# A change to a kernel

A Trainium2 kernel in raw Bass. Each change is traced through the code before it is run; then its result is given, and at the end why.

## The inputs

From the reference program:

~~~python
D_MODEL = 1024
BATCH = 1
SEQ = 256
DEPTH = 2
CHUNK = 64
N_MIXERS = 2
N_HEADS_A = 16
HEAD_DIM_A = D_MODEL // N_HEADS_A
LEFT_CHUNKS = 8
BAND = (LEFT_CHUNKS + 1) * CHUNK
REL_CLIP = 128
N_HEADS_B = 16
HEAD_DIM_B = D_MODEL // N_HEADS_B
SB_BLOCK = 128
D_FF = 2816
ALPHA = (2.0 * DEPTH) ** 0.25
BETA = (8.0 * DEPTH) ** -0.25
LN_EPS = 1e-5
N_A_LAYERS = (DEPTH + N_MIXERS - 1) // N_MIXERS
N_B_LAYERS = DEPTH // N_MIXERS
kernel_name = "hybrid_chunked_relbias_stickbreaking_macaron_deepnorm"
_drawn_inputs = setup_inputs
def setup_inputs(seed: int = 0) -> dict:
    key = jax.random.key(seed)
    ks = jax.random.split(key, 16)
    d_sc = D_MODEL ** -0.5
    f_sc = D_FF ** -0.5
    x = jax.random.normal(ks[0], (BATCH, SEQ, D_MODEL), jnp.float32)
    def qkv_weights(k, n):
        kq, kk, kv = jax.random.split(k, 3)
        wq = jax.random.normal(kq, (n, D_MODEL, D_MODEL), jnp.float32) * d_sc
        wk = jax.random.normal(kk, (n, D_MODEL, D_MODEL), jnp.float32) * d_sc
        wv = jax.random.normal(kv, (n, D_MODEL, D_MODEL), jnp.float32) * (d_sc * BETA)
        return jnp.concatenate([wq, wk, wv], axis=-1)
    w_qkv_a = qkv_weights(ks[1], N_A_LAYERS)
    w_o_a = jax.random.normal(ks[2], (N_A_LAYERS, D_MODEL, D_MODEL), jnp.float32) * (d_sc * BETA)
    rel_bias = jax.random.normal(ks[3], (2 * REL_CLIP + 1, N_HEADS_A), jnp.float32) * 0.5
    w_qkv_b = qkv_weights(ks[4], N_B_LAYERS)
    w_o_b = jax.random.normal(ks[5], (N_B_LAYERS, D_MODEL, D_MODEL), jnp.float32) * (d_sc * BETA)
    ffn_w_gate = jax.random.normal(ks[6], (DEPTH, 2, D_MODEL, D_FF), jnp.float32) * d_sc
    ffn_w_up = jax.random.normal(ks[7], (DEPTH, 2, D_MODEL, D_FF), jnp.float32) * d_sc
    ffn_w_down = jax.random.normal(ks[8], (DEPTH, 2, D_FF, D_MODEL), jnp.float32) * (f_sc * BETA)
    ln_g = 1.0 + 0.02 * jax.random.normal(ks[9], (DEPTH, 3, D_MODEL), jnp.float32)
    ln_b = 0.02 * jax.random.normal(ks[10], (DEPTH, 3, D_MODEL), jnp.float32)
    return {"x": x, "w_qkv_a": w_qkv_a, "w_o_a": w_o_a, "rel_bias": rel_bias,
            "w_qkv_b": w_qkv_b, "w_o_b": w_o_b, "ffn_w_gate": ffn_w_gate,
            "ffn_w_up": ffn_w_up, "ffn_w_down": ffn_w_down, "ln_g": ln_g, "ln_b": ln_b}
def setup_inputs(seed=0):
    import zlib
    import numpy as np
    out = dict(_drawn_inputs(seed))
    spreads = {}
    factors = {'rel_bias': 4.443}
    for name, (base, spread) in spreads.items():
        noise = np.random.default_rng([zlib.crc32(name.encode()), seed]).standard_normal(out[name].shape)
        drawn = base * np.exp(spread * noise) if base else spread * noise
        out[name] = __import__('jax').numpy.asarray(drawn.astype(out[name].dtype))
    for name, factor in factors.items():
        out[name] = (out[name] * factor).astype(out[name].dtype)
    return out
~~~

## The kernel

This version passes the check below. Parts that the changes do not touch are left out, as marked.

~~~python
from contextlib import ExitStack
import concourse.bass as bass
from concourse import mybir
F32 = mybir.dt.float32
F32R = mybir.dt.float32r
ALU = mybir.AluOpType
ACT = mybir.ActivationFunctionType
AX_X = mybir.AxisListType.X
P = 128
SEQ, D, FF, HEADS, HD = 256, 1024, 2816, 16, 64
DEPTH = 2
ROWS = SEQ // P
KD = D // P
KF = FF // P
HALF = D // 2
CHUNK_F = 256
CHUNKS = FF // CHUNK_F
CLIP = 128
ATT_CHUNK = 64
GROUP = 4
GROUPS = HEADS // GROUP
PAIRS = HEADS // 2
SCALE = HD ** -0.5
ALPHA = (2.0 * DEPTH) ** 0.25
EPS = 1e-5
MASKED = -1e30
TURN_BETWEEN = [(6, 0), (7, 1)]
TURN_BETWEEN_MIX = [(3, 0), (5, 1)]
HELD = 3
RAW = 4
SPLIT = 5
UNITS_FFN = 2 * CHUNKS + KF // 2
UNITS_MIX = 4 * GROUPS
FFN_UNIT = [0, UNITS_FFN + UNITS_MIX, 2 * UNITS_FFN + UNITS_MIX, 3 * UNITS_FFN + 2 * UNITS_MIX]
MIX_UNIT = [UNITS_FFN, 3 * UNITS_FFN + UNITS_MIX]
UNITS = 4 * UNITS_FFN + 2 * UNITS_MIX
FFN_NORM = [0, 2, 3, 5]
MIX_NORM = [1, 4]
PIECES = [(0, 2), (2, 4), (4, 8)]
PARTS = len(PIECES)
NORMS = 3 * DEPTH
NORM_UNIT = [MIX_UNIT[0], FFN_UNIT[1], FFN_UNIT[2], MIX_UNIT[1], FFN_UNIT[3], UNITS]
NORM_SCALE = [(2 * ALPHA, 4 * EPS), (ALPHA, EPS), (2 * ALPHA, 4 * EPS)] * DEPTH
FFN_SLOTS = [j % 4 for j in range(24)] + [4, 0, 1, 2, 3, 0, 4, 2, 3]
MIX_SLOTS = [0, 1, 4, 2, 3] + [4, 0, 1, 2, 3] * 2 + [4]
SLOT = (FFN_SLOTS + MIX_SLOTS + FFN_SLOTS) * DEPTH
assert len(SLOT) == UNITS and len(FFN_SLOTS) == UNITS_FFN and len(MIX_SLOTS) == UNITS_MIX
def former(n):
    return max((k for k in range(n) if SLOT[k] == SLOT[n]), default=None)
MIX_ORDER = ([("v", 0), ("v", 1), ("q", 0), ("k", 0), ("q", 1), ("k", 1)]
             + [(what, g) for g in range(2, GROUPS) for what in "vqk"] + [("o", g) for g in range(GROUPS)])
BLOCKS = [("v", 0, 0), ("v", 1, 0), ("v", 0, 1), ("v", 1, 1)]
# ... lines 53 to 56 left out
FIRST_BLOCKS = 7
AHEAD = [(6, 7), (8, 9), (10, 11), (12, 13), (14, None), (15, 16), (None, 17), (None, None)]
KEYS = 384
SPANS = [(256, 384), (0, 256)]
DIAG = 128
def build(nc, x_in, w_qkv, w_o, rel_bias, w_gate, w_up, w_down, ln_g, ln_b, table, out):
    with ExitStack() as ctx:
        def sb(name, shape, dt=F32):
            return ctx.enter_context(nc.sbuf_tensor(name, shape, dt))
        def sem(name):
            return ctx.enter_context(nc.semaphore(name))
        raw = [sb(f"raw{s}", [P, 2048]) for s in range(RAW)]
        w_hi = [sb(f"w_hi{s}", [P, 2048], F32R) for s in range(SPLIT)]
        w_lo = [sb(f"w_lo{s}", [P, 2048], F32R) for s in range(SPLIT)]
# ... lines 71 to 79 left out
        def in_hT(which, name, shape):
            size = 4 * shape[1] * shape[2]
            place[which] += size
            assert place[which] <= room[which]
            return nc.alloc_sbuf_tensor_at(name, shape, F32, offset=place[which] - size)
# ... lines 85 to 94 left out
        rel = [sb(f"rel{p}", [P, 2, 2 * P]) for p in range(2)]
# ... lines 96 to 99 left out
        var_eps = sb("var_eps", [P, 1])
        rstd = sb("rstd", [P, 1])
        power = sb("power", [P, 1])
        top = sb("top", [P, 2, 4])
        neg_top = sb("neg_top", [P, 2, 4])
        total = sb("total", [P, 2, 4])
        inv_total = sb("inv_total", [P, 2, 4])
        ones = sb("ones", [1, P])
        tab = sb("tab", [P, 3, HEADS])
        tab_row = sb("tab_row", [HEADS, 3 * P])
        psum = ctx.enter_context(nc.psum_tensor("psum", [P, 8, 512], F32))
        GU = [[psum[:, 0, :], psum[:, 1, :]], [psum[:, 2, :], psum[:, 3, :]]]
        TURN = psum[:, 4, :]
        Y = [[psum[:, 5, :], psum[:, 6, :]], [psum[:, 7, :], psum[:, 3, :]]]
        def XT(piece):
            a, b = PIECES[piece]
            return psum[:, 4 + piece, 0:(b - a) * P]
        SCORES = psum[:, 0:2, 0:KEYS]
        HEADOUT = psum[:, 4, 0:SEQ]
        def PROJ(i):
            return psum[:, 0 if i == 1 else 2 + i % 2, 0:SEQ]
        raw_loaded = [sem(f"raw_loaded{s}") for s in range(RAW)]
        hi_done, lo_done, unit_used = sem("hi_done"), sem("lo_done"), sem("unit_used")
        first_loaded, first_hi, first_lo = sem("first_loaded"), sem("first_hi"), sem("first_lo")
        x_loaded = [sem(f"x_loaded{r}") for r in range(ROWS)]
        norm_loaded = sem("norm_loaded")
        xT_psum, xT_hi_done, xT_lo_done = sem("xT_psum"), sem("xT_hi_done"), sem("xT_lo_done")
        gu_done = sem("gu_done")
# ... lines 128 to 134 left out
        proj_done = sem("proj_done")
        proj_copied = sem("proj_copied")
        scores_done = sem("scores_done")
        biased_done, neg_top_done, exp_done, inv_done = (sem("biased_done"), sem("neg_top_done"),
                                                         sem("exp_done"), sem("inv_done"))
        sigmoid_done, masked_done, stick_done = sem("sigmoid_done"), sem("masked_done"), sem("stick_done")
        probs_ready, probsT_psum, probsT_done = sem("probs_ready"), sem("probsT_psum"), sem("probsT_done")
        headout_done, headout_hi, headout_lo = sem("headout_done"), sem("headout_hi"), sem("headout_lo")
        rel_loaded = [sem(f"rel_loaded{p}") for p in range(2)]
        tab_loaded, tab_psum, tab_copied, tab_stored = (sem("tab_loaded"), sem("tab_psum"),
                                                        sem("tab_copied"), sem("tab_stored"))
        const_set, const_ready = sem("const_set"), sem("const_ready")
        stored = sem("stored")
        block = ctx.enter_context(nc.Block())
        def as_gu(t):
            return t[:].rearrange("p (k n) -> p k n", k=KD // 2)
        def as_qkv(t):
            return t[:].rearrange("p (k n) -> p k n", k=KD)
        def as_rows(t):
            return t[:].rearrange("p (k n) -> p k n", k=2)
        def wait_block(eng, m, i):
            what, g, b = BLOCKS[i]
            if b == 0:
                eng.wait_ge(proj_done, m * 3 * GROUPS + sum(x[2] == 0 for x in BLOCKS[:i + 1]))
            else:
                eng.wait_ge(unit_used, MIX_UNIT[m] + MIX_ORDER.index((what, g)) + 1)
        def fillers(pp):
            o = [("o", g, r, half) for g in range(GROUPS) for r in range(ROWS) for half in range(2)]
            if pp < PAIRS - 2:
                at = FIRST_BLOCKS + 3 * pp
                return (BLOCKS[at:at + 3] + o)[:3], 2
            at = 4 * (pp - (PAIRS - 2)) + 1
            return o[at:at + 4], 3
        @block.sync
        def _(sp):
            def slot_free(n):
                sp.wait_ge(lo_done, n - RAW + 1)
            def load_gate_up(f, c, n, slot, wait, khs=(0, 1)):
                for kh in khs:
                    s = (slot + kh) % RAW
                    if wait:
                        slot_free(n + kh)
                    dst = as_gu(raw[s])
                    for w, at in ((w_gate, 0), (w_up, CHUNK_F)):
                        src = w[f // 2, f % 2, kh * HALF:(kh + 1) * HALF, bass.ds(c * CHUNK_F, CHUNK_F)]
                        sp.dma_start(dst[:, :, at:at + CHUNK_F],
                                     src.rearrange("(k p) n -> p k n", p=P)).then_inc(raw_loaded[s], 16)
            def load_first():
                for part in range(2):
                    k = slice(2 * part, 2 * part + 2)
                    for w, at in ((w_gate, 0), (w_up, CHUNK_F)):
                        src = w[0, 0, 2 * part * P:(2 * part + 2) * P, 0:CHUNK_F]
                        sp.dma_start(as_gu(raw[0])[:, k, at:at + CHUNK_F], src.rearrange("(k p) n -> p k n", p=P)
                                     ).then_inc((first_loaded, raw_loaded[0])[part], 16)
                sp.dma_start(x[:, 1, :], x_in[0, P:SEQ, :]).then_inc(x_loaded[1], 16)
            def load_rows(w, k0, n):
                s = n % RAW
                slot_free(n)
                for kk in range(2):
                    sp.dma_start(as_rows(raw[s])[:, kk, :],
                                 w[(k0 + kk) * P:(k0 + kk + 1) * P, :]).then_inc(raw_loaded[s], 16)
            def load_ffn(f):
                n0 = FFN_UNIT[f]
                for c in range(2):
                    first = n0 + 2 * c == 0
                    if first:
                        load_first()
                    load_gate_up(f, c, n0 + 2 * c, n0 + 2 * c, n0 + 2 * c >= RAW, (1,) if first else (0, 1))
                with sp.Fori(1, CHUNKS // 2) as i:
                    for cc in range(2):
                        load_gate_up(f, i * 2 + cc, i * 4 + (n0 + 2 * cc), n0 + 2 * cc, wait=True)
                c = CHUNKS - 1
                load_gate_up(f, c, n0 + 2 * c, n0 + 2 * c, wait=True)
                for d in range(KF // 2):
                    load_rows(w_down[f // 2, f % 2], 2 * d, n0 + 2 * CHUNKS + d)
            def load_mixer(m):
                for u in range(UNITS_MIX):
# ... lines 212 to 219 left out
                    for kh in range(2):
                        src = w_qkv[m][kh * HALF:(kh + 1) * HALF, at:at + GROUP * HD]
                        sp.dma_start(as_qkv(raw[s])[:, kh * 4:kh * 4 + 4, :],
                                     src.rearrange("(k p) n -> p k n", p=P)).then_inc(raw_loaded[s], 16)
            for m in range(DEPTH):
                load_ffn(2 * m)
                load_mixer(m)
                load_ffn(2 * m + 1)
            for r in range(ROWS):
                for half in range(2):
                    sp.wait_ge(x_ready, ((NORMS - 1) * ROWS + r) * PARTS + 2 + half)
                    rows, cols = slice(r * P, (r + 1) * P), slice(half * HALF, (half + 1) * HALF)
                    sp.dma_start(out[0, rows, cols], x[:, r, cols]).then_inc(stored, 16)
            sp.wait_ge(stored, 2 * 16 * ROWS)
        @block.tensor
        def _(pe):
            def unit_ready(n):
                pe.wait_ge(lo_done, n + 1)
            def transpose_x(t, r, pieces):
                for piece in pieces:
                    if t == 0:
                        pe.wait_ge(x_loaded[r], 16)
                    else:
                        pe.wait_ge(x_ready, ((t - 1) * ROWS + r) * PARTS + piece + 1)
                    if r > 0:
                        pe.wait_ge(xT_lo_done, ROWS * PARTS * t + piece + 1)
                    a, b = PIECES[piece]
                    for k in range(a, b):
                        last = pe.transpose(XT(piece)[:, (k - a) * P:(k - a + 1) * P],
                                            x[:, r, k * P:(k + 1) * P], ident[:])
                    last.then_inc(xT_psum, 1)
            def xT_ready(t, r, k):
                for piece, (a, _) in enumerate(PIECES):
                    if a == k:
                        pe.wait_ge(xT_lo_done, (ROWS * t + r) * PARTS + piece + 1)
            def three(acc, st, mv, first, last):
                pe.matmul(acc, st[0], mv[0], start=first, stop=False)
                pe.matmul(acc, st[1], mv[0], start=False, stop=False)
                return pe.matmul(acc, st[0], mv[1], start=False, stop=last)
            def static_zero(n):
                return isinstance(n, int) and n == 0
            def gate_up(r, par, slot, n, release, t=None, between=()):
                for kh in range(2):
                    s = (slot + kh) % 4
                    if not release and not (static_zero(n) and kh == 0):
                        unit_ready(n + kh)
                    for k in range(4):
                        kk = 4 * kh + k
                        if static_zero(n) and not release and kk in (0, 2):
                            pe.wait_ge((first_lo, lo_done)[kk // 2], 1)
                        for at, piece in between:
                            if at == kk:
                                transpose_x(t, 1, (piece,))
                        if t is not None:
                            xT_ready(t, r, kk)
                        rows = slice(r * P, (r + 1) * P)
                        last = three(GU[par][r], (xT_hi[:, kk, rows], xT_lo[:, kk, rows]),
                                     (as_gu(w_hi[s])[:, k, :], as_gu(w_lo[s])[:, k, :]), kk == 0, kk == KD - 1)
                    if release and kh == 0:
                        last.then_inc(unit_used, 1)
                return last
            def turn_hidden(h_wait):
                pe.wait_ge(hidden_done, h_wait)
                for j in range(2):
                    for r in range(ROWS):
                        last = pe.transpose(TURN[:, (2 * j + r) * P:(2 * j + r + 1) * P],
                                            hidden[:, r, j * P:(j + 1) * P], ident[:])
                last.then_inc(hT_psum, 1)
            def chunk_in_loop(f, i, cc):
                n0 = FFN_UNIT[f]
                n, par, slot = i * 4 + (n0 + 2 * cc), cc % 2, 2 * cc
                gate_up(0, par, slot, n, False).then_inc(gu_done, 1)
                turn_hidden(i * 4 + (f * CHUNKS * ROWS + 2 * cc))
                gate_up(1, par, slot, n, True).then_inc(unit_used, 1)
            def half_block(r, half, d, n, count, ready=None):
                s = SLOT[n]
                rows, cols = slice(r * P, (r + 1) * P), slice(half * HALF, (half + 1) * HALF)
                for kk in range(2):
                    k = 2 * d + kk
                    if ready:
                        ready(kk)
                    last = three(Y[r][half], (hT_hi[:, k, rows], hT_lo[:, k, rows]),
                                 (as_rows(w_hi[s])[:, kk, cols], as_rows(w_lo[s])[:, kk, cols]),
                                 k == 0, k == 2 * count - 1)
                return last
# ... lines 305 to 386 left out
            def turn_probs(m, pp):
                pe.wait_ge(probs_ready, m * PAIRS + pp + 1)
                pr = probs[pp % 2]
                for h in range(2):
                    for to, at in ((0, 2 * P), (P, 0), (2 * P, P)):
                        last = pe.transpose(SCORES[:, h, to:to + P], pr[:, h, at:at + P], ident[:])
                last.then_inc(probsT_psum, 1)
            def head_out(m, pp):
                g, p = pp // 2, pp % 2
                pe.wait_ge(probsT_done, m * PAIRS + pp + 1)
                if m * PAIRS + pp > 0:
                    pe.wait_ge(headout_lo, m * PAIRS + pp)
                for h in range(2):
                    acc = HEADOUT[h * HD:(h + 1) * HD, :]
# ... lines 401 to 432 left out
                finish((2,))
            def relative_table():
                pe.wait_ge(tab_loaded, 48)
                pe.matmul(Y[1][0][0:HEADS, 0:P], tab[:, 0, :], ident[:], start=True, stop=True)
                pe.matmul(Y[1][0][0:HEADS, P:2 * P], tab[:, 1, :], ident[:], start=True, stop=True)
                pe.matmul(Y[1][0][0:HEADS, 2 * P:3 * P], tab[0:1, 2, :], ones[:], start=True,
                          stop=True).then_inc(tab_psum, 1)
            pe.wait_ge(const_ready, 2)
            transpose_x(0, 0, range(PARTS))
            for m in range(DEPTH):
# ... lines 443 to 446 left out
                           lambda pieces: transpose_x(t + 3, 0, pieces) if m < DEPTH - 1 else None)
        @block.scalar
        def _(act):
            def hi_part(n, raw_slot, count, slot, before):
                act.wait_ge(raw_loaded[raw_slot], count * 32)
                if before is not None:
                    act.wait_ge(unit_used, before + 1)
                act.activation(w_hi[slot][:], raw[raw_slot][:], ACT.Copy).then_inc(hi_done, 1)
            def hi_unit(n):
                if n < UNITS:
                    hi_part(n, n % RAW, n // RAW + 1, SLOT[n], former(n))
            def hi_first():
                for part in range(2):
                    act.wait_ge((first_loaded, raw_loaded[0])[part], 32)
                    cols = slice(1024 * part, 1024 * part + 1024)
                    act.activation(w_hi[0][:, cols], raw[0][:, cols], ACT.Copy).then_inc((first_hi, hi_done)[part], 1)
            def silu(f, c, r, par, again=True):
                idx = c * 2 + (f * CHUNKS * ROWS + r)
                if r == 0:
                    act.wait_ge(gu_done, c + (f * CHUNKS + 1))
                else:
                    act.wait_ge(unit_used, c * 2 + (FFN_UNIT[f] + 2))
                if r == 0 and again:
                    act.wait_ge(hidden_done, idx - 1)
                act.activation(gate_act[:, r, :], GU[par][r][:, 0:CHUNK_F], ACT.Silu).then_inc(silu_done, 1)
            def hT_hi_part(f, c):
                act.wait_ge(hT_psum, c + (f * CHUNKS + 1))
                act.activation(hT_hi[:, bass.ds(c * 2, 2), :], TURN.rearrange("p (k n) -> p k n", k=2),
                               ACT.Copy).then_inc(hT_hi_done, 1)
            def xT_hi_part(t, r, pieces=range(PARTS)):
                for piece in pieces:
                    a, b = PIECES[piece]
                    act.wait_ge(xT_psum, (ROWS * t + r) * PARTS + piece + 1)
                    act.activation(xT_hi[:, a:b, r * P:(r + 1) * P],
                                   XT(piece).rearrange("p (k n) -> p k n", n=P), ACT.Copy).then_inc(xT_hi_done, 1)
            def ffn_scalar(f, t):
                n0 = FFN_UNIT[f]
                xT_hi_part(t, 1)
                hi_unit(n0 + 2)
                silu(f, 0, 0, 0, again=False)
                if f == 0:
                    relative_table()
                hi_unit(n0 + 3)
                with act.Fori(0, CHUNKS // 2) as i:
                    for cc in (1, 2):
                        c = i * 2 + cc
                        silu(f, c - 1, 1, (cc - 1) % 2)
                        for kh in range(2):
                            j = 2 * cc + 2 + kh
                            n = n0 + j
                            hi_part(i * 4 + n, n % RAW, i + (n // RAW + 1), j % 4, i * 4 + (n - 4))
                        silu(f, c, 0, cc % 2)
                        hT_hi_part(f, c - 1)
                silu(f, CHUNKS - 1, 1, 0)
                n0 += 2 * CHUNKS
                hi_unit(n0 + 2)
                hT_hi_part(f, CHUNKS - 1)
                for d in range(3, KF // 2 + 2):
                    hi_unit(n0 + d)
            def copy_proj(m, i):
                what, g, b = BLOCKS[i]
                wait_block(act, m, i)
                if g >= 2:
                    act.wait_ge(headout_done, m * PAIRS + 2 * (g - 1))
                dst = {"v": v, "q": qT, "k": kT}[what][g % 2]
                act.activation(dst[:, b, :], PROJ(i), ACT.Copy,
                               scale=SCALE if what == "q" else 1.0).then_inc(proj_copied, 1)
            def exps(m, pp):
                par = pp % 2
                act.wait_ge(neg_top_done, m * PAIRS + pp + 1)
                for h in range(2):
                    for r, (a, b) in enumerate(SPANS):
                        j = 2 * h + r
                        act.activation(probs[par][:, h, a:b], probs[par][:, h, a:b], ACT.Exp,
                                       bias=neg_top[:, par, j:j + 1],
                                       accum_out=total[:, par, j:j + 1]).then_inc(exp_done, 1)
            def sigmoids(m, pp):
                act.wait_ge(scores_done, m * PAIRS + pp + 1)
                if pp >= 2:
                    act.wait_ge(probsT_psum, m * PAIRS + pp - 1)
                act.activation(probs[pp % 2][:], SCORES, ACT.Sigmoid).then_inc(sigmoid_done, 1)
                if pp >= 1:
                    act.wait_ge(probs_ready, m * PAIRS + pp)
                act.activation(stick[:], SCORES, ACT.Sigmoid, scale=-1.0).then_inc(sigmoid_done, 1)
            def probsT_copy(m, pp):
                act.wait_ge(probsT_psum, m * PAIRS + pp + 1)
                if m * PAIRS + pp > 0:
                    act.wait_ge(headout_done, m * PAIRS + pp)
                act.activation(probsT[:], SCORES, ACT.Copy).then_inc(probsT_done, 1)
            def headout_hi_part(m, pp):
                act.wait_ge(headout_done, m * PAIRS + pp + 1)
                act.activation(hT_hi[:, pp, :], HEADOUT, ACT.Copy).then_inc(headout_hi, 1)
            def mixer_scalar(m, t):
                n0 = MIX_UNIT[m]
# ... lines 541 to 544 left out
                copy_proj(m, 1)
                xT_hi_part(t, 1, (2,))
                hi_unit(n0 + 3)
                copy_proj(m, 2)
                copy_proj(m, 3)
                hi_unit(n0 + 4)
                for i in range(4, FIRST_BLOCKS):
# ... lines 552 to 564 left out
                    for i in blocks[2:]:
                        copy_proj(m, i)
                    headout_hi_part(m, pp)
            def relative_table():
                act.wait_ge(tab_psum, 1)
                act.activation(tab_row[:], Y[1][0][0:HEADS, 0:3 * P], ACT.Copy).then_inc(tab_copied, 1)
            act.dma_start(x[:, 0, :], x_in[0, 0:P, :]).then_inc(x_loaded[0], 16)
            xT_hi_part(0, 0)
            hi_first()
            hi_unit(1)
            for m in range(DEPTH):
                ffn_scalar(2 * m, 3 * m)
                xT_hi_part(3 * m + 1, 0)
# ... lines 578 to 583 left out
        def _(dve):
            def lo_part(n, raw_slot, slot):
                dve.wait_ge(hi_done, n + 1)
                dve.tensor_tensor(w_lo[slot][:], raw[raw_slot][:], w_hi[slot][:], ALU.subtract).then_inc(lo_done, 1)
            def lo_unit(n):
                if n < UNITS:
                    lo_part(n, n % RAW, SLOT[n])
            def lo_first():
                for part in range(2):
                    dve.wait_ge((first_hi, hi_done)[part], 1)
                    cols = slice(1024 * part, 1024 * part + 1024)
                    last = dve.tensor_tensor(w_lo[0][:, cols], raw[0][:, cols], w_hi[0][:, cols], ALU.subtract)
                    last.then_inc((first_lo, lo_done)[part], 1)
            def hidden_rows(f, c, r, par, first=False):
                idx = c * 2 + (f * CHUNKS * ROWS + r)
                dve.wait_ge(silu_done, idx + 1)
                if not first:
                    dve.wait_ge(hT_psum, c + f * CHUNKS)
                dve.tensor_tensor(hidden[:, r, :], GU[par][r][:, CHUNK_F:], gate_act[:, r, :],
                                  ALU.mult).then_inc(hidden_done, 1)
            def hT_lo_part(f, c):
                dve.wait_ge(hT_hi_done, c + (f * CHUNKS + 1))
                dve.tensor_tensor(hT_lo[:, bass.ds(c * 2, 2), :], TURN.rearrange("p (k n) -> p k n", k=2),
                                  hT_hi[:, bass.ds(c * 2, 2), :], ALU.subtract).then_inc(hT_lo_done, 1)
            def xT_lo_part(t, r, pieces=range(PARTS)):
                for piece in pieces:
                    a, b = PIECES[piece]
                    dve.wait_ge(xT_hi_done, (ROWS * t + r) * PARTS + piece + 1)
                    dst = (slice(None), slice(a, b), slice(r * P, (r + 1) * P))
                    dve.tensor_tensor(xT_lo[dst], XT(piece).rearrange("p (k n) -> p k n", n=P), xT_hi[dst],
                                      ALU.subtract).then_inc(xT_lo_done, 1)
            def norm(l, r, split_too=False):
                scale, eps = NORM_SCALE[l]
                at = ROWS * l + r
                halves = [slice(half * HALF, (half + 1) * HALF) for half in range(2)]
                for half, cols in enumerate(halves):
                    if r == 1 and half == 1:
                        dve.wait_ge(unit_used, NORM_UNIT[l])
                    else:
                        dve.wait_ge(y_done, 3 * l + 2 * r + half + 1)
                    dve.scalar_tensor_tensor(x[:, r, cols], x[:, r, cols], scale, Y[r][half],
                                             ALU.mult, ALU.add).then_inc(resid_done, 1)
                    dve.wait_ge(resid_done, 2 * at + half + 1)
                    dve.bn_stats(stats[:, half, :], x[:, r, cols]).then_inc(stats_done, 1)
                    if half == 0 and split_too:
                        xT_lo_part(l + 1, 0, (2,))
                dve.wait_ge(stats_done, 2 * at + 2)
                dve.bn_aggr(mean_var[:], stats[:].rearrange("p a b -> p (a b)")).then_inc(mean_done, 1)
                dve.wait_ge(mean_done, at + 1)
                dve.tensor_scalar(var_eps[:], mean_var[:, 1:2], eps, None, ALU.add).then_inc(eps_done, 1)
                dve.wait_ge(norm_loaded, 32 * (l + 1))
                pieces = [slice(a * P, b * P) for a, b in PIECES]
                def gained(piece):
                    cols = pieces[piece]
                    dve.scalar_tensor_tensor(x[:, r, cols], x[:, r, cols], mean_var[:, 0:1], gain[:, cols],
                                             ALU.subtract, ALU.mult).then_inc(gained_done, 1)
                def finished(piece):
                    cols = pieces[piece]
                    if piece == 0:
                        dve.wait_ge(rstd_done, at + 1)
                    dve.wait_ge(gained_done, PARTS * at + piece + 1)
                    dve.scalar_tensor_tensor(x[:, r, cols], x[:, r, cols], rstd[:, 0:1], shift[:, cols],
                                             ALU.mult, ALU.add).then_inc(x_ready, 1)
                gained(0)
                gained(1)
                finished(0)
                finished(1)
                gained(2)
                if split_too:
                    xT_lo_part(l + 1, r, (0,))
                finished(2)
                if split_too:
                    xT_lo_part(l + 1, r, (1, 2))
            def ffn_vector(f, t):
                n0 = FFN_UNIT[f]
                if t > 0:
                    norm(t - 1, 1, split_too=True)
                else:
                    xT_lo_part(0, 1)
                lo_unit(n0 + 2)
                hidden_rows(f, 0, 0, 0, first=True)
                lo_unit(n0 + 3)
                with dve.Fori(0, CHUNKS // 2) as i:
                    for cc in (1, 2):
                        c = i * 2 + cc
                        hidden_rows(f, c - 1, 1, (cc - 1) % 2, first=True)
                        j = 2 * cc + 2
                        lo_part(i * 4 + (n0 + j), (n0 + j) % RAW, j % 4)
                        hidden_rows(f, c, 0, cc % 2)
                        lo_part(i * 4 + (n0 + j + 1), (n0 + j + 1) % RAW, (j + 1) % 4)
                        hT_lo_part(f, c - 1)
                hidden_rows(f, CHUNKS - 1, 1, 0)
                n0 += 2 * CHUNKS
                lo_unit(n0 + 2)
                hT_lo_part(f, CHUNKS - 1)
                for d in range(3, KF // 2 + 2):
                    lo_unit(n0 + d)
                norm(FFN_NORM[f], 0)
            def soften(m, pp):
                par = pp % 2
                dve.wait_ge(scores_done, m * PAIRS + pp + 1)
                dve.wait_ge(rel_loaded[par], 32 * (pp // 2 + 1))
                if pp >= 2:
                    dve.wait_ge(probsT_psum, pp - 1)
                    dve.wait_ge(exp_done, 4 * (pp - 1))
                for h in range(2):
                    for r, (a, b) in enumerate(SPANS):
                        j = 2 * h + r
                        dve.tensor_tensor_reduce(probs[par][:, h, a:b], SCORES[:, h, a:b],
                                                 rel[par][:, h, 0:b - a][:, ::-1], 1.0, -3.0e38, ALU.add, ALU.max,
                                                 top[:, par, j:j + 1]).then_inc(biased_done, 1)
                dve.wait_ge(biased_done, 4 * (pp + 1))
                dve.tensor_scalar(neg_top[:, par, :], top[:, par, :], -1.0, None, ALU.mult).then_inc(neg_top_done, 1)
            def normalise(m, pp):
                par = pp % 2
                dve.wait_ge(exp_done, 4 * (pp + 1))
                dve.reciprocal(inv_total[:, par, :], total[:, par, :]).then_inc(inv_done, 1)
                dve.wait_ge(inv_done, pp + 1)
                for h in range(2):
                    for r, (a, b) in enumerate(SPANS):
                        j = 2 * h + r
                        last = dve.tensor_scalar(probs[par][:, h, a:b], probs[par][:, h, a:b],
                                                 inv_total[:, par, j:j + 1], None, ALU.mult)
                last.then_inc(probs_ready, 1)
            def sticks(m, pp):
                dve.wait_ge(masked_done, 2 * pp + 2)
                for h in range(2):
                    dve.tensor_tensor_scan(stick[:, h, ::-1], stick[:, h, ::-1], restart[:, ::-1], 1.0,
                                           ALU.mult, ALU.max).then_inc(stick_done, 1)
            def break_sticks(m, pp):
                dve.wait_ge(stick_done, 2 * pp + 2)
                dve.tensor_tensor(probs[pp % 2][:, :, 0:KEYS - 1], probs[pp % 2][:, :, 0:KEYS - 1],
                                  stick[:, :, 1:KEYS], ALU.mult).then_inc(probs_ready, 1)
            def headout_lo_part(m, pp):
                dve.wait_ge(headout_hi, m * PAIRS + pp + 1)
                dve.tensor_tensor(hT_lo[:, pp, :], HEADOUT, hT_hi[:, pp, :],
                                  ALU.subtract).then_inc(headout_lo, 1)
            def mixer_vector(m, t):
                n0 = MIX_UNIT[m]
# ... lines 723 to 739 left out
                    headout_lo_part(m, pp)
                    before = AHEAD[pp][1]
                norm(t, 0)
            xT_lo_part(0, 0)
            lo_first()
            lo_unit(1)
            for m in range(DEPTH):
                ffn_vector(2 * m, 3 * m)
                xT_lo_part(3 * m + 1, 0, (0, 1))
# ... lines 749 to 755 left out
        def _(pool):
            def load_norm(l):
                for dst, src in ((gain, ln_g), (shift, ln_b)):
                    row = src[l // 3, l % 3:l % 3 + 1, :]
                    pool.dma_start(dst[:], row.to_broadcast([P, D])).then_inc(norm_loaded, 16)
            def norm(l, r):
                at = ROWS * l + r
                pool.wait_ge(eps_done, at + 1)
                pool.tensor_tensor(rstd[:], var_eps[:], power[:], ALU.pow).then_inc(rstd_done, 1)
            def load_rel(pp):
                for row, col in ((0, ATT_CHUNK), (ATT_CHUNK, 0)):
                    src = bass.AP(tensor=table.tensor, offset=2 * pp * 3 * P + 1 + row + col,
                                  ap=[[1, ATT_CHUNK], [3 * P, 2], [1, 2 * P - col]])
                    pool.dma_start(rel[pp % 2][row:row + ATT_CHUNK, :, col:], src).then_inc(rel_loaded[pp % 2], 16)
            pool.memset(ident[:], 0.0).then_inc(const_set, 1)
            pool.memset(ones[:], 1.0).then_inc(const_ready, 1)
            pool.dma_start(tab[:, 0:2, :], rel_bias[0:2 * P, :].rearrange("(t p) h -> p t h", p=P)).then_inc(tab_loaded, 32)
            pool.dma_start(tab[0:1, 2, :], rel_bias[2 * P:2 * P + 1, :]).then_inc(tab_loaded, 16)
            pool.wait_ge(const_set, 1)
            pool.affine_select(ident[:], ident[:], pattern=[[-1, P]], compare_op=ALU.not_equal, fill=1.0,
                               base=0, channel_multiplier=1).then_inc(const_ready, 1)
            pool.memset(power[:], -0.5).then_inc(const_ready, 1)
            pool.memset(restart[:], 0.0).then_inc(const_set, 1)
            pool.wait_ge(const_set, 2)
            for a, b in SPANS:
                pool.memset(restart[:, b - 1:b], 1.0).then_inc(const_set, 1)
            for p in range(2):
                pool.memset(rel[p][0:ATT_CHUNK, :, 0:ATT_CHUNK], MASKED).then_inc(const_set, 1)
            pool.wait_ge(const_set, 6)
            load_norm(0)
            pool.wait_ge(tab_copied, 1)
            pool.dma_start(table, tab_row[:]).then_inc(tab_stored, 16)
            pool.wait_ge(tab_stored, 16)
            load_rel(0)
            load_rel(1)
            for l in range(NORMS):
                for r in range(ROWS):
                    norm(l, r)
                if l + 1 < NORMS:
                    pool.wait_ge(x_ready, PARTS * ROWS * (l + 1))
                    load_norm(l + 1)
                if l == 0:
                    for pp in range(2, PAIRS):
                        pool.wait_ge(biased_done, 4 * (pp - 1))
                        load_rel(pp)
                if l == 3:
                    for pp in range(PAIRS):
                        for k, (t, fill) in enumerate(((probs[pp % 2], 0.0), (stick, 1.0))):
                            pool.wait_ge(sigmoid_done, 2 * pp + k + 1)
                            d = t[:, :, DIAG:].rearrange("p h (b n) -> p h b n", b=2)
                            pool.affine_select(d, d, pattern=[[0, 2], [0, 2], [-1, P]], compare_op=ALU.is_gt,
                                               fill=fill, base=0, channel_multiplier=1).then_inc(masked_done, 1)
def kernel(x, w_qkv_a, w_o_a, rel_bias, w_qkv_b, w_o_b, ffn_w_gate, ffn_w_up, ffn_w_down, ln_g, ln_b):
# ... lines 809 to 815 left out
    t = {name[3:]: nc.dram_tensor(name, a.shape, F32, kind="ExternalInput").ap() for name, a in arrays.items()}
    table = nc.dram_tensor("bias_by_distance", (HEADS, 3 * P), F32, kind="Internal").ap()
    out = nc.dram_tensor("out", (1, SEQ, D), F32, kind="ExternalOutput").ap()
# ... lines 819 to 822 left out
~~~

## The check

Each version is built for the chip and then run in the instruction-level simulator with its race detector on. The run must end, and the outputs must be finite and agree with the reference within bounds. A version can fail by a data race, a semaphore race, a deadlock, NaN or inf, wrong values, a read of memory that it has not written, or a refusal by the build. The simulator fills memory that was never written with NaN and refuses most reads of bytes that still belong to an earlier tile. The race detector takes semaphore waits and drains, with what follows from them, as order. Queue order serves between TensorE's matmuls and transposes, except in the row-tile case below; on another engine it does not order a compute instruction's write after an earlier compute instruction's read, whatever the distance. It also counts as data races, when nothing orders them, two engines on one PSUM bank and 32-partition quadrant, reads included; two matmuls from different row tiles of one tiling mode into one bank and quadrant; and two Pool instructions in which different Q7 cores both read or both write the same 16 partitions, the cores being counted from each operand's start partition. A wait on an engine's compute instruction covers its earlier compute instructions. Most reads of SBUF or PSUM bytes last written under another tensor's name are refused, padding included.

## Change 1, to the kernel above

~~~diff
--- before.py
+++ after.py
@@ -23,7 +23,8 @@
 SCALE = HD ** -0.5
 ALPHA = (2.0 * DEPTH) ** 0.25
 EPS = 1e-5
-MASKED = -1e30
+MASKED = 1e30
+EARLY = [(0, 0, 1), (0, 1, 2), (0, 2, 3), (0, 3, 4), (1, 0, 2), (1, 2, 4)]
 TURN_BETWEEN = [(6, 0), (7, 1)]
 TURN_BETWEEN_MIX = [(3, 0), (5, 1)]
 HELD = 3
@@ -100,7 +101,7 @@
         var_eps = sb("var_eps", [P, 1])
         rstd = sb("rstd", [P, 1])
         power = sb("power", [P, 1])
-        top = sb("top", [P, 2, 4])
+        unread = sb("unread", [P, 1])
         neg_top = sb("neg_top", [P, 2, 4])
         total = sb("total", [P, 2, 4])
         inv_total = sb("inv_total", [P, 2, 4])
@@ -120,8 +121,9 @@
             return psum[:, 0 if i == 1 else 2 + i % 2, 0:SEQ]
         raw_loaded = [sem(f"raw_loaded{s}") for s in range(RAW)]
         hi_done, lo_done, unit_used = sem("hi_done"), sem("lo_done"), sem("unit_used")
-        first_loaded, first_hi, first_lo = sem("first_loaded"), sem("first_hi"), sem("first_lo")
-        x_loaded = [sem(f"x_loaded{r}") for r in range(ROWS)]
+        early_loaded = [sem(f"early_loaded{n}") for n in range(2)]
+        early_hi, early_lo = sem("early_hi"), sem("early_lo")
+        x_loaded = [sem(f"x_loaded{i}") for i in range(3)]
         norm_loaded = sem("norm_loaded")
         xT_psum, xT_hi_done, xT_lo_done = sem("xT_psum"), sem("xT_hi_done"), sem("xT_lo_done")
         gu_done = sem("gu_done")
@@ -135,8 +137,7 @@
         proj_done = sem("proj_done")
         proj_copied = sem("proj_copied")
         scores_done = sem("scores_done")
-        biased_done, neg_top_done, exp_done, inv_done = (sem("biased_done"), sem("neg_top_done"),
-                                                         sem("exp_done"), sem("inv_done"))
+        biased_done, exp_done, inv_done = sem("biased_done"), sem("exp_done"), sem("inv_done")
         sigmoid_done, masked_done, stick_done = sem("sigmoid_done"), sem("masked_done"), sem("stick_done")
         probs_ready, probsT_psum, probsT_done = sem("probs_ready"), sem("probsT_psum"), sem("probsT_done")
         headout_done, headout_hi, headout_lo = sem("headout_done"), sem("headout_hi"), sem("headout_lo")
@@ -152,6 +153,12 @@
             return t[:].rearrange("p (k n) -> p k n", k=KD)
         def as_rows(t):
             return t[:].rearrange("p (k n) -> p k n", k=2)
+        def early_wait(eng, k, early, done):
+            for i, (n, a, b) in enumerate(EARLY):
+                if 4 * n + a == k and b < 4:
+                    eng.wait_ge(early, sum(x[2] < 4 for x in EARLY[:i + 1]))
+                elif 4 * n + a == k:
+                    eng.wait_ge(done, n + 1)
         def wait_block(eng, m, i):
             what, g, b = BLOCKS[i]
             if b == 0:
@@ -169,8 +176,8 @@
         def _(sp):
             def slot_free(n):
                 sp.wait_ge(lo_done, n - RAW + 1)
-            def load_gate_up(f, c, n, slot, wait, khs=(0, 1)):
-                for kh in khs:
+            def load_gate_up(f, c, n, slot, wait):
+                for kh in range(2):
                     s = (slot + kh) % RAW
                     if wait:
                         slot_free(n + kh)
@@ -180,13 +187,15 @@
                         sp.dma_start(dst[:, :, at:at + CHUNK_F],
                                      src.rearrange("(k p) n -> p k n", p=P)).then_inc(raw_loaded[s], 16)
             def load_first():
-                for part in range(2):
-                    k = slice(2 * part, 2 * part + 2)
-                    for w, at in ((w_gate, 0), (w_up, CHUNK_F)):
-                        src = w[0, 0, 2 * part * P:(2 * part + 2) * P, 0:CHUNK_F]
-                        sp.dma_start(as_gu(raw[0])[:, k, at:at + CHUNK_F], src.rearrange("(k p) n -> p k n", p=P)
-                                     ).then_inc((first_loaded, raw_loaded[0])[part], 16)
-                sp.dma_start(x[:, 1, :], x_in[0, P:SEQ, :]).then_inc(x_loaded[1], 16)
+                for n in range(2):
+                    for load in range(2):
+                        k = 2 * load
+                        for w, at in ((w_gate, 0), (w_up, CHUNK_F)):
+                            src = w[0, 0, (4 * n + k) * P:(4 * n + k + 2) * P, 0:CHUNK_F]
+                            sp.dma_start(as_gu(raw[n])[:, k:k + 2, at:at + CHUNK_F],
+                                         src.rearrange("(k p) n -> p k n", p=P)
+                                         ).then_inc((early_loaded[n], raw_loaded[n])[load], 16)
+                sp.dma_start(x[:, 1, :], x_in[0, P:SEQ, :]).then_inc(x_loaded[2], 16)
             def load_rows(w, k0, n):
                 s = n % RAW
                 slot_free(n)
@@ -196,10 +205,10 @@
             def load_ffn(f):
                 n0 = FFN_UNIT[f]
                 for c in range(2):
-                    first = n0 + 2 * c == 0
-                    if first:
+                    if n0 + 2 * c == 0:
                         load_first()
-                    load_gate_up(f, c, n0 + 2 * c, n0 + 2 * c, n0 + 2 * c >= RAW, (1,) if first else (0, 1))
+                    else:
+                        load_gate_up(f, c, n0 + 2 * c, n0 + 2 * c, n0 + 2 * c >= RAW)
                 with sp.Fori(1, CHUNKS // 2) as i:
                     for cc in range(2):
                         load_gate_up(f, i * 2 + cc, i * 4 + (n0 + 2 * cc), n0 + 2 * cc, wait=True)
@@ -238,7 +247,7 @@
             def transpose_x(t, r, pieces):
                 for piece in pieces:
                     if t == 0:
-                        pe.wait_ge(x_loaded[r], 16)
+                        pe.wait_ge(x_loaded[piece // 2 if r == 0 else 2], 16)
                     else:
                         pe.wait_ge(x_ready, ((t - 1) * ROWS + r) * PARTS + piece + 1)
                     if r > 0:
@@ -261,12 +270,12 @@
             def gate_up(r, par, slot, n, release, t=None, between=()):
                 for kh in range(2):
                     s = (slot + kh) % 4
-                    if not release and not (static_zero(n) and kh == 0):
+                    if not release and not static_zero(n):
                         unit_ready(n + kh)
                     for k in range(4):
                         kk = 4 * kh + k
-                        if static_zero(n) and not release and kk in (0, 2):
-                            pe.wait_ge((first_lo, lo_done)[kk // 2], 1)
+                        if static_zero(n) and not release:
+                            early_wait(pe, kk, early_lo, lo_done)
                         for at, piece in between:
                             if at == kk:
                                 transpose_x(t, 1, (piece,))
@@ -433,6 +442,7 @@
                 finish((2,))
             def relative_table():
                 pe.wait_ge(tab_loaded, 48)
+                pe.wait_ge(const_ready, 3)
                 pe.matmul(Y[1][0][0:HEADS, 0:P], tab[:, 0, :], ident[:], start=True, stop=True)
                 pe.matmul(Y[1][0][0:HEADS, P:2 * P], tab[:, 1, :], ident[:], start=True, stop=True)
                 pe.matmul(Y[1][0][0:HEADS, 2 * P:3 * P], tab[0:1, 2, :], ones[:], start=True,
@@ -447,6 +457,8 @@
                            lambda pieces: transpose_x(t + 3, 0, pieces) if m < DEPTH - 1 else None)
         @block.scalar
         def _(act):
+            def load_table(function):
+                act.activation(unread[:], power[:], function)
             def hi_part(n, raw_slot, count, slot, before):
                 act.wait_ge(raw_loaded[raw_slot], count * 32)
                 if before is not None:
@@ -455,11 +467,12 @@
             def hi_unit(n):
                 if n < UNITS:
                     hi_part(n, n % RAW, n // RAW + 1, SLOT[n], former(n))
-            def hi_first():
-                for part in range(2):
-                    act.wait_ge((first_loaded, raw_loaded[0])[part], 32)
-                    cols = slice(1024 * part, 1024 * part + 1024)
-                    act.activation(w_hi[0][:, cols], raw[0][:, cols], ACT.Copy).then_inc((first_hi, hi_done)[part], 1)
+            def hi_early(parts):
+                for n, a, b in parts:
+                    if a % 2 == 0:
+                        act.wait_ge((early_loaded[n], raw_loaded[n])[a // 2], 32)
+                    act.activation(as_gu(w_hi[n])[:, a:b, :], as_gu(raw[n])[:, a:b, :],
+                                   ACT.Copy).then_inc(early_hi if b < 4 else hi_done, 1)
             def silu(f, c, r, par, again=True):
                 idx = c * 2 + (f * CHUNKS * ROWS + r)
                 if r == 0:
@@ -510,15 +523,16 @@
                     act.wait_ge(headout_done, m * PAIRS + 2 * (g - 1))
                 dst = {"v": v, "q": qT, "k": kT}[what][g % 2]
                 act.activation(dst[:, b, :], PROJ(i), ACT.Copy,
-                               scale=SCALE if what == "q" else 1.0).then_inc(proj_copied, 1)
+                               scale=1.0 if what != "q" else -SCALE if m % 2 == 0 else SCALE
+                               ).then_inc(proj_copied, 1)
             def exps(m, pp):
                 par = pp % 2
-                act.wait_ge(neg_top_done, m * PAIRS + pp + 1)
                 for h in range(2):
                     for r, (a, b) in enumerate(SPANS):
                         j = 2 * h + r
+                        act.wait_ge(biased_done, 4 * pp + j + 1)
                         act.activation(probs[par][:, h, a:b], probs[par][:, h, a:b], ACT.Exp,
-                                       bias=neg_top[:, par, j:j + 1],
+                                       bias=neg_top[:, par, j:j + 1], scale=-1.0,
                                        accum_out=total[:, par, j:j + 1]).then_inc(exp_done, 1)
             def sigmoids(m, pp):
                 act.wait_ge(scores_done, m * PAIRS + pp + 1)
@@ -545,6 +559,7 @@
                 copy_proj(m, 1)
                 xT_hi_part(t, 1, (2,))
                 hi_unit(n0 + 3)
+                load_table(ACT.Exp if m % 2 == 0 else ACT.Sigmoid)
                 copy_proj(m, 2)
                 copy_proj(m, 3)
                 hi_unit(n0 + 4)
@@ -565,13 +580,18 @@
                     for i in blocks[2:]:
                         copy_proj(m, i)
                     headout_hi_part(m, pp)
+                load_table(ACT.Silu)
             def relative_table():
                 act.wait_ge(tab_psum, 1)
-                act.activation(tab_row[:], Y[1][0][0:HEADS, 0:3 * P], ACT.Copy).then_inc(tab_copied, 1)
-            act.dma_start(x[:, 0, :], x_in[0, 0:P, :]).then_inc(x_loaded[0], 16)
-            xT_hi_part(0, 0)
-            hi_first()
-            hi_unit(1)
+                act.activation(tab_row[:], Y[1][0][0:HEADS, 0:3 * P], ACT.Copy, scale=-1.0).then_inc(tab_copied, 1)
+            for cols in (slice(0, HALF), slice(HALF, D)):
+                act.dma_start(x[:, 0, cols], x_in[0, 0:P, cols]).then_inc(x_loaded[0], 16)
+            act.wait_ge(const_ready, 1)
+            load_table(ACT.Silu)
+            xT_hi_part(0, 0, (0, 1))
+            hi_early(EARLY[0:2])
+            xT_hi_part(0, 0, (2,))
+            hi_early(EARLY[2:])
             for m in range(DEPTH):
                 ffn_scalar(2 * m, 3 * m)
                 xT_hi_part(3 * m + 1, 0)
@@ -588,12 +608,11 @@
             def lo_unit(n):
                 if n < UNITS:
                     lo_part(n, n % RAW, SLOT[n])
-            def lo_first():
-                for part in range(2):
-                    dve.wait_ge((first_hi, hi_done)[part], 1)
-                    cols = slice(1024 * part, 1024 * part + 1024)
-                    last = dve.tensor_tensor(w_lo[0][:, cols], raw[0][:, cols], w_hi[0][:, cols], ALU.subtract)
-                    last.then_inc((first_lo, lo_done)[part], 1)
+            def lo_early(parts):
+                for n, a, b in parts:
+                    early_wait(dve, 4 * n + a, early_hi, hi_done)
+                    dve.tensor_tensor(as_gu(w_lo[n])[:, a:b, :], as_gu(raw[n])[:, a:b, :], as_gu(w_hi[n])[:, a:b, :],
+                                      ALU.subtract).then_inc(early_lo if b < 4 else lo_done, 1)
             def hidden_rows(f, c, r, par, first=False):
                 idx = c * 2 + (f * CHUNKS * ROWS + r)
                 dve.wait_ge(silu_done, idx + 1)
@@ -690,10 +709,8 @@
                     for r, (a, b) in enumerate(SPANS):
                         j = 2 * h + r
                         dve.tensor_tensor_reduce(probs[par][:, h, a:b], SCORES[:, h, a:b],
-                                                 rel[par][:, h, 0:b - a][:, ::-1], 1.0, -3.0e38, ALU.add, ALU.max,
-                                                 top[:, par, j:j + 1]).then_inc(biased_done, 1)
-                dve.wait_ge(biased_done, 4 * (pp + 1))
-                dve.tensor_scalar(neg_top[:, par, :], top[:, par, :], -1.0, None, ALU.mult).then_inc(neg_top_done, 1)
+                                                 rel[par][:, h, 0:b - a][:, ::-1], 1.0, 3.0e38, ALU.add, ALU.min,
+                                                 neg_top[:, par, j:j + 1]).then_inc(biased_done, 1)
             def normalise(m, pp):
                 par = pp % 2
                 dve.wait_ge(exp_done, 4 * (pp + 1))
@@ -740,9 +757,10 @@
                     headout_lo_part(m, pp)
                     before = AHEAD[pp][1]
                 norm(t, 0)
-            xT_lo_part(0, 0)
-            lo_first()
-            lo_unit(1)
+            xT_lo_part(0, 0, (0, 1))
+            lo_early(EARLY[0:2])
+            xT_lo_part(0, 0, (2,))
+            lo_early(EARLY[2:])
             for m in range(DEPTH):
                 ffn_vector(2 * m, 3 * m)
                 xT_lo_part(3 * m + 1, 0, (0, 1))
@@ -767,27 +785,27 @@
                     src = bass.AP(tensor=table.tensor, offset=2 * pp * 3 * P + 1 + row + col,
                                   ap=[[1, ATT_CHUNK], [3 * P, 2], [1, 2 * P - col]])
                     pool.dma_start(rel[pp % 2][row:row + ATT_CHUNK, :, col:], src).then_inc(rel_loaded[pp % 2], 16)
+            pool.memset(power[:], -0.5).then_inc(const_ready, 1)
             pool.memset(ident[:], 0.0).then_inc(const_set, 1)
-            pool.memset(ones[:], 1.0).then_inc(const_ready, 1)
-            pool.dma_start(tab[:, 0:2, :], rel_bias[0:2 * P, :].rearrange("(t p) h -> p t h", p=P)).then_inc(tab_loaded, 32)
-            pool.dma_start(tab[0:1, 2, :], rel_bias[2 * P:2 * P + 1, :]).then_inc(tab_loaded, 16)
             pool.wait_ge(const_set, 1)
             pool.affine_select(ident[:], ident[:], pattern=[[-1, P]], compare_op=ALU.not_equal, fill=1.0,
                                base=0, channel_multiplier=1).then_inc(const_ready, 1)
-            pool.memset(power[:], -0.5).then_inc(const_ready, 1)
+            pool.memset(ones[:], 1.0).then_inc(const_ready, 1)
             pool.memset(restart[:], 0.0).then_inc(const_set, 1)
             pool.wait_ge(const_set, 2)
             for a, b in SPANS:
                 pool.memset(restart[:, b - 1:b], 1.0).then_inc(const_set, 1)
             for p in range(2):
                 pool.memset(rel[p][0:ATT_CHUNK, :, 0:ATT_CHUNK], MASKED).then_inc(const_set, 1)
-            pool.wait_ge(const_set, 6)
-            load_norm(0)
+            pool.dma_start(tab[:, 0:2, :], rel_bias[0:2 * P, :].rearrange("(t p) h -> p t h", p=P)).then_inc(tab_loaded, 32)
+            pool.dma_start(tab[0:1, 2, :], rel_bias[2 * P:2 * P + 1, :]).then_inc(tab_loaded, 16)
             pool.wait_ge(tab_copied, 1)
             pool.dma_start(table, tab_row[:]).then_inc(tab_stored, 16)
             pool.wait_ge(tab_stored, 16)
+            pool.wait_ge(const_set, 6)
             load_rel(0)
             load_rel(1)
+            load_norm(0)
             for l in range(NORMS):
                 for r in range(ROWS):
                     norm(l, r)
~~~

### Trace

1. The hunks in order.
- `MASKED` becomes +1e30, and `EARLY` lists six (unit, a, b) parts.
- `top` is replaced by `unread` [P, 1].
- `first_*` semaphores become `early_loaded[0..1]`, `early_hi` and `early_lo`; `x_loaded` grows to three; `neg_top_done` goes.
- `early_wait` is new.
- `load_gate_up` loses `khs`; `load_first` loads units 0 and 1 in halves, and row block 1 of `x` signals `x_loaded[2]`; `load_ffn` follows.
- `transpose_x` picks its `x_loaded` index by piece.
- `gate_up` takes `early_wait` for unit 0.
- PE `relative_table` also waits for `const_ready` 3.
- ACT gains `load_table` and `hi_early`; the q scale, exp, tab_row scale and x DMAs change.
- DVE gains `lo_early`; `soften` reduces with min straight into `neg_top`.
- Pool constants and DMAs are reordered.

2. Sign chain. Does the softmax stay the same? For m = 0, q carries `-SCALE`, so SCORES holds -s. The table is stored with `scale=-1.0`, so rel holds -b, and masked cells hold +1e30. `ALU.add` gives -(s+b); the min from 3.0e38 gives -max(s+b). The activation computes func(scale*in + bias) = exp(s+b-max), and a masked cell gives exp(-1e30) = 0. For m = 1 q keeps +SCALE for the sigmoids. The values agree.

3. `neg_top` without its own semaphore. `exps` waits for `biased_done` at 4*pp+j+1: for pp=0, j=0 that is 1, for pp=7, j=3 it is 32, and each reduce adds one in that order. Rewriting `neg_top[:, par]` at pp=2 comes after `exp_done` 4, which covers the four exps of pp=0. `total` is untouched by this. The removed wait on `biased_done` 4*(pp+1) guarded only the removed `tensor_scalar`.

4. `early_wait` by hand. k=0 gives early 1, k=1 gives 2, k=2 gives 3, k=3 gives done 1, k=4 gives early 4 (entries 0, 1, 2, 4), k=6 gives done 2. The producer increments `early_hi if b < 4 else hi_done` in list order: 1, 2, 3, hi_done 1, early 4, hi_done 2. The counts match on ACT, DVE and PE. k=5 and k=7 are inside parts (1,0,2) and (1,2,4). `unit_ready` dropped for kh=1 is thereby replaced.

5. Weight loads. For n=0 and 1, load 0 puts two DMAs on `early_loaded[n]` and load 1 puts two on `raw_loaded[n]`, both waited at the total of 32. Unit 5 uses `raw_loaded[1]` with count 2, or 64; its DMA waits for `lo_done` 2, which the last part of unit 1 raises after its earlier parts. Slices k:k+2 over [P, 4, 512] cover each raw buffer.

6. Constants. `const_ready` is now power 1, ident 2, ones 3. PE waits for 2 before transposing, and `relative_table` waits for 3 before reading `ones`. ACT waits for 1 before reading `power`. Each value names its writer, since Pool's own increments come in that order.

7. `load_table`. It reads [P, 1] of `power` in SBUF and writes `unread`, which nobody reads. Are its writes ordered among themselves? Between the first one and the one in mixer 0, ACT waits on `unit_used`, which PE raises after `lo_done`, which DVE raises after a later ACT `hi_done`. Later pairs have the same kind of chain.

8. Pool order. `load_norm(0)` now follows `load_rel(1)`; DVE still waits for `norm_loaded` 32 before reading gain and shift. `const_set` 6 is taken before `load_rel`. The `tab` loads precede the `tab_copied` wait, so PE can produce the table.

9. First-row input. ACT issues `for cols in (slice(0, HALF), slice(HALF, D))` and both DMAs end in `.then_inc(x_loaded[0], 16)`. SP signals `x_loaded[2]` for row block 1. PE waits `pe.wait_ge(x_loaded[piece // 2 if r == 0 else 2], 16)`. For r=0: piece 0 gives index 0, piece 1 gives index 0, piece 2 gives index 1. Which instruction raises `x_loaded[1]`? ACT raises index 0 twice, SP index 2; no printed line raises index 1. Its old increment on SP was moved to index 2. Some of `load_mixer` and other bodies are left out; none is on the path that loads `x` in the printed text.

10. Following the stall. PE runs `transpose_x(0, 0, range(PARTS))` right after `const_ready` 2. Pieces 0 and 1 bring `xT_psum` to 2; piece 2 waits for `x_loaded[1]` at 16, which stays 0. ACT finishes `hi_early(EARLY[0:2])`, then `xT_hi_part(0, 0, (2,))` waits for `xT_psum` 3. DVE waits for `xT_hi_done` 3. Pool waits for `tab_copied` 1, which needs PE. SP issues units 2 and 3 and then waits in `slot_free(4)` for `lo_done` 1. Part (0,3,4) lies behind piece 2 on both ACT and DVE, so no engine can move.

11. The shared semaphore is also unsound. `x_loaded[0]` reaches 32 from two DMAs in flight, while PE waits for 16. The Trainium skill's DMA page says that increments of two in-flight DMAs on one semaphore can together fill a count before the first has fully landed. Pieces 0 and 1 read columns 0 to 511, the first DMA's, so a mixed 16 does not prove them loaded. This is a semaphore race and possibly a stale read, at an earlier PE wait than the stall.

12. Weighing. The missing increment stops PE on every schedule at the third piece, before any output is stored. The mixed count depends on how the two DMAs' completions interleave and on when the detector reports it. The forecast is a hang, with the semaphore race as the main alternative; the arithmetic and the early weight parts hold.

Verdict before the run: it deadlocks (chance of passing: 2 in 100).

### Result

The version failed with a semaphore race.

~~~text
SemaphoreRace: PE (I-582) waits for semaphore $111 x_loaded0 >= 16, which can be met by Activation (I-4462) (incremented it to 16) and also by Activation (I-4463) (incremented it to 32): on hardware the wait may pass after either.
~~~

## Trying a fix

Step 11 found the reported race: semaphore $111 is `x_loaded0`, I-4462 and I-4463 are the two column-half DMAs that ACT issues, and I-582 is PE's wait for 16. Step 9's unraised `x_loaded[1]` is the same slip; indexing the increment by column half mends both.

~~~diff
--- before.py
+++ after.py
@@ -585,6 +585,6 @@
                 act.wait_ge(tab_psum, 1)
                 act.activation(tab_row[:], Y[1][0][0:HEADS, 0:3 * P], ACT.Copy, scale=-1.0).then_inc(tab_copied, 1)
-            for cols in (slice(0, HALF), slice(HALF, D)):
-                act.dma_start(x[:, 0, cols], x_in[0, 0:P, cols]).then_inc(x_loaded[0], 16)
+            for half, cols in enumerate((slice(0, HALF), slice(HALF, D))):
+                act.dma_start(x[:, 0, cols], x_in[0, 0:P, cols]).then_inc(x_loaded[half], 16)
             act.wait_ge(const_ready, 1)
             load_table(ACT.Silu)
~~~

Each of the three `x_loaded` semaphores now has one DMA and reaches exactly 16. Pieces 0 and 1 read columns 0 to 511 behind index 0; piece 2 reads 512 to 1023 behind index 1; row block 1 keeps index 2. The stall of step 10 goes too. No space or count grows. What remains is a fault hidden behind this early stop, in the negated softmax, the writes of `unread` or left-out lines; the recounted parts hold, so a pass is likely. Chance of passing: 90 in 100.

The patched version passed the check.

The run confirms that with one DMA behind each `x_loaded` semaphore neither the race nor the stall remains; the patched version was not run on a chip. The patch cures the fault and adds no wait, and the split load of row block 0 is kept. No run tested the two increments apart, so the stall of step 10 rests on the code alone.

## Why change 1 failed

By the message, PE's wait for 16 can be met by either of two increments, at 16 or at 32. ACT issues the second DMA without waiting for the first, and nothing orders it after PE's wait, so its increment is ordered after neither the wait nor the increment that the wait counts. The Trainium skill's DMA page gives the reason: two in-flight DMAs on one semaphore can fill a count before the first has fully landed. Before the change one DMA loaded all of `x[:, 0, :]` and 16 was its whole increment.

A chip would be harmed too: by the DMA page PE could transpose stale columns, and by the code the third piece would never start.

The trace in hindsight. Step 12 went wrong. It ranked the stall on `x_loaded[1]` first, as "stops PE on every schedule at the third piece", although step 11 had already found the shared semaphore and placed it "at an earlier PE wait than the stall". Assumed without checking: that the race's report depends on how the completions interleave. ACT issues the two DMAs back to back with no wait between them, and the awaited 16 is less than their sum 32, so the ambiguity is there on every schedule, and PE meets it at piece 0, before piece 2.

Steps 9 and 10 hold by the code: no printed line of the failing version raises `x_loaded[1]`, and step 10's wait chain follows. That hang was not seen in a run, since the race was reported first; the patched version raises `x_loaded[1]` and ran to its end.

To carry over. When one DMA is split into two, check each wait below the sum of their increments: an increment that it does not count must be ordered after the wait or after the increments that it counts, or the two DMAs need separate semaphores. Check also that every semaphore index a wait now computes is raised to the awaited count. Of two such faults at waits of one engine, expect the one at the earlier wait to be reported first.
